# A change to a kernel

A Trainium2 kernel in Tile. Each change is traced through the code before it is run; then its result is given, and at the end why.

## The inputs

From the reference program:

~~~python
D_MODEL = 2048
BATCH = 1
SEQ = 256
DEPTH = 1
RWKV_WIDTH = 1024
RWKV_HEAD_DIM = 64
RWKV_HEADS = RWKV_WIDTH // RWKV_HEAD_DIM
DECAY_LORA = 64
ICLR_LORA = 64
GN_EPS = 64e-5
MOBA_WIDTH = 1024
MOBA_HEAD_DIM = 64
MOBA_HEADS = MOBA_WIDTH // MOBA_HEAD_DIM
MOBA_BLOCK = 256
MOBA_TOPK = 3
QUERY_CHUNK = 16
RMS_EPS = 1e-6
NEG_INF = -1e30
IN_SPLITS = (RWKV_WIDTH, RWKV_WIDTH, RWKV_WIDTH, RWKV_WIDTH, DECAY_LORA, ICLR_LORA,
             MOBA_WIDTH, MOBA_WIDTH, MOBA_WIDTH, MOBA_WIDTH, D_MODEL, D_MODEL)
IN_COLS = 4 * RWKV_WIDTH + DECAY_LORA + ICLR_LORA + 4 * MOBA_WIDTH + 2 * D_MODEL
kernel_name = "hybrid_rwkv7_moba_gated_block"
_first_inputs = setup_inputs
_narrow_inputs = setup_inputs
~~~

The reference program's inputs, by name, type and shape:

~~~text
x: float32 [1, 256, 2048]
norm_w: float32 [1, 2048]
w_in: float32 [1, 2048, 12416]
mu_r: float32 [1, 1024]
mu_k: float32 [1, 1024]
mu_v: float32 [1, 1024]
mu_w: float32 [1, 64]
mu_a: float32 [1, 64]
w0: float32 [1, 1024]
w_decay_up: float32 [1, 64, 1024]
a0: float32 [1, 1024]
w_iclr_up: float32 [1, 64, 1024]
k_k: float32 [1, 1024]
k_a: float32 [1, 1024]
r_k: float32 [1, 1024]
gn_w: float32 [1, 1024]
gn_b: float32 [1, 1024]
q_norm_w: float32 [1, 64]
k_norm_w: float32 [1, 64]
w_proj_rwkv: float32 [1, 1024, 2048]
w_proj_moba: float32 [1, 1024, 2048]
w_out: float32 [1, 2048, 2048]
~~~

## The kernel

This version passes the check below. Parts that the changes do not touch are left out, as marked.

~~~python
import math
from contextlib import ExitStack
import concourse.bass as bass
import concourse.tile as tile
from concourse import mybir
from concourse.masks import make_identity
from concourse._compat import with_exitstack
F32 = mybir.dt.float32
F32R = mybir.dt.float32r
BF16 = mybir.dt.bfloat16
U8 = mybir.dt.uint8
AF = mybir.ActivationFunctionType
ALU = mybir.AluOpType
AX = mybir.AxisListType
P = 128
D = 2048
S = 256
KT = D // P
IN_COLS = 12416
GN_EPS = 64e-5
RMS_EPS = 1e-6
LAM = math.exp(-0.5)
C_R, C_K, C_V, C_ZA, C_WD = 0, 1024, 2048, 3072, 4096
C_Q, C_KQ, C_VQ, C_ZB = 4224, 5248, 6272, 7296
C_GA, C_GB = 8320, 10368
PV_NORM, PV_MUR, PV_MUK, PV_MUV, PV_W0, PV_A0 = 0, 16, 24, 32, 40, 48
PV_KK, PV_KA, PV_RK, PV_GW, PV_GB = 56, 64, 72, 80, 88
PV_MUWA, PV_QN, PV_KN, PV_N = 96, 97, 98, 99
@with_exitstack
def tile_hybrid_block(ctx: ExitStack, tc: tile.TileContext, x, pv, wdu, wau,
                      w_in, w_pr, w_pm, w_out, out):
    nc = tc.nc
    act, dve, pool, pe, sp = nc.scalar, nc.vector, nc.gpsimd, nc.tensor, nc.sync
    cp = ctx.enter_context(tc.tile_pool(name="cp", bufs=1))
    wp = ctx.enter_context(tc.tile_pool(name="wp", bufs=2))
    sb = ctx.enter_context(tc.tile_pool(name="sb", bufs=1))
    dp = ctx.enter_context(tc.tile_pool(name="dp", bufs=1, space=bass.MemoryType.DRAM))
    pm = ctx.enter_context(tc.tile_pool(name="pm", bufs=4, space=bass.MemoryType.PSUM))
    psd = ctx.enter_context(tc.tile_pool(name="psd", bufs=4, space=bass.MemoryType.PSUM))
    cnt = [0]
    def nm(s):
        cnt[0] += 1
        return f"{s}_{cnt[0]}"
    def T(tag, shape, dt=F32, bufs=1):
        return sb.tile(shape, dt, tag=tag, name=nm(tag), bufs=bufs)
    def PSM():
        return pm.tile([P, 512], F32, tag="pm", name=nm("pm"))
    def PSS():
        return psd.tile([P, 512], F32, tag="ps", name=nm("ps"))
    def C(name, shape, dt=F32):
        return cp.tile(shape, dt, tag=name, name=name)
    def f32(ap):
        return ap.bitcast(F32)
    xs = [[T(t, [P, 1024]) for t in row] for row in (("k", "cs"), ("a", "kk"))]
    def load_x(c0, c1):
        for t in range(2):
            sp.dma_start(xs[t][c0 // 1024][:, c0 % 1024:(c1 - 1) % 1024 + 1],
                         x[t * P:(t + 1) * P, c0:c1])
    load_x(0, 512)
    epsr = C("epsr", [P, 1])
    pool.memset(epsr, RMS_EPS)
    ident = C("ident", [P, P])
    make_identity(nc, ident)
    PV = C("pv", [P, PV_N])
    pool.dma_start(PV, pv)
    warm = C("warm", [P, 1])
    act.activation(warm, epsr, AF.Sqrt)
    epsg = C("epsg", [P, 1])
    pool.memset(epsg, GN_EPS)
    m2 = C("m2", [P, 2, 64], U8)
    mq = C("mq", [P, 2, P], U8)
    mtmp = T("LL1", [P, 3, P])
    mone = T("sg", [P, P])
    pool.memset(mone, 1.0)
    for i, (step, op) in enumerate(((1, ALU.is_gt), (1, ALU.is_ge), (-1, ALU.is_ge))):
        pool.affine_select(mtmp[:, i, :], mone, pattern=[[step, P]], compare_op=op, fill=0.0, base=0,
                           channel_multiplier=-step)
    for i in range(2):
        for p in range(2):
            sl = slice(64 * p, 64 * p + 64)
            dve.tensor_copy(m2[sl, i, :], mtmp[sl, i, sl])
    dve.tensor_copy(mq[:, 1, :], mtmp[:, 2, :])
    dve.tensor_copy(mq[:, 0, :], mone)
    bones = C("bones", [P, P], F32R)
    pool.memset(mone, 0.0)
    pool.memset(mone[0:64, 0:64], 1.0)
    pool.memset(mone[64:128, 64:128], 1.0)
    dve.tensor_copy(bones, mone)
    sel2 = C("sel2", [P, 2])
    pool.memset(sel2, 0.0)
    pool.memset(sel2[0:64, 0:1], 1.0)
    pool.memset(sel2[64:128, 1:2], 1.0)
    rst = C("rst", [P, 16, 65], BF16)
    pool.memset(rst, 1.0)
    pool.memset(rst[:, :, 0:1], 0.0)
    omu = C("omu", [P, 25])
    dve.tensor_scalar(omu[:, 0:24], PV[:, PV_MUR:PV_MUR + 24], -1.0, 1.0, ALU.mult, ALU.add)
    dve.tensor_scalar(omu[:, 24:25], PV[:, PV_MUWA:PV_MUWA + 1], -1.0, 1.0, ALU.mult, ALU.add)
    LL = [T(f"LL{p}", [P, 4, 4, 2, 64]) for p in range(2)]
    X64 = T("X64", [P, 16, 64])
    for ap in (LL[0], LL[1], X64):
        pool.memset(ap, 0.0)
    xh = C("xh", [P, KT, S], F32R)
    xl = C("xl", [P, KT, S], F32R)
# ... lines 105 to 108 left out
    def turn_x(*js):
        for j in js:
            turned[j] = pt = PSS()
            for t in range(2):
                for i in range(2):
                    k = 2 * j + i
                    pe.transpose(pt[:, i * S + t * P:i * S + (t + 1) * P],
                                 xs[t][k // 8][:, (k % 8) * P:(k % 8 + 1) * P], ident)
    def scale_hi(j, i):
        k = 2 * j + i
        act.activation(xh[:, k, :], turned[j][:, i * S:(i + 1) * S], AF.Identity,
                       scale=PV[:, PV_NORM + k:PV_NORM + k + 1])
    def scale_lo(j, i):
        k = 2 * j + i
        dve.scalar_tensor_tensor(xl[:, k, :], turned[j][:, i * S:(i + 1) * S],
                                 PV[:, PV_NORM + k:PV_NORM + k + 1], f32(xh[:, k, :]),
                                 ALU.mult, ALU.subtract)
    sqd = T("ep", [P, 1024])
    def square_x(t, hf):
        act.activation(sqd, xs[t][hf], AF.Square, accum_out=ssx[:, t, hf:hf + 1])
    def rms_x():
        dve.tensor_reduce(rsx, ssx, AX.X, ALU.add)
        act.activation(rsx, rsx, AF.Sqrt, bias=epsr, scale=1.0 / D)
        dve.reciprocal(rsx, rsx)
        pt = PSS()
        for t in range(2):
            pe.transpose(pt[:, t * P:(t + 1) * P], rsx[:, t:t + 1].to_broadcast([P, P]), ident)
        dve.tensor_copy(rbc, pt[:, 0:S])
    rbc2 = rbc.rearrange("p (o t) -> p o t", o=1).to_broadcast([P, 2, S])
    def normed(o, ps):
        dve.tensor_tensor(o.rearrange("p (f t) -> p f t", f=2), ps.rearrange("p (f t) -> p f t", f=2),
                          rbc2, ALU.mult)
# ... lines 141 to 143 left out
    def add_side(gen, mark=None):
        queue.append((gen, mark))
    def step(q):
        while q:
            gen, mark = q[0]
            try:
                next(gen)
                return
            except StopIteration:
                q.pop(0)
                if mark:
                    done.add(mark)
    def step_urgent():
        for gen in list(urgent):
            try:
                next(gen)
            except StopIteration:
                urgent.remove(gen)
    def pump():
        step_urgent()
        step(queue)
    def drain(mark=None):
        while (queue or urgent) and (mark is None or mark not in done):
            step_urgent()
            step(queue)
    jobs = []
    def split_hi(job, i=None):
        if not i:
            job["hi"] = wp.tile([P, 1024], F32R, tag="hi", name=nm("hi"), bufs=3)
            job["src"] = job["raw"][:, job["hf"] * 1024:(job["hf"] + 1) * 1024]
        c = slice(0, 1024) if i is None else slice(512 * i, 512 * i + 512)
        act.activation(job["hi"][:, c], job["src"][:, c], AF.Copy)
    def split_lo(job, i=None):
        if not i:
            job["lo"] = wp.tile([P, 1024], F32R, tag="lo", name=nm("lo"), bufs=3)
        c = slice(0, 1024) if i is None else slice(512 * i, 512 * i + 512)
        dve.tensor_tensor(job["lo"][:, c], job["src"][:, c], f32(job["hi"][:, c]), ALU.subtract)
    loads = []
    def emit_load(j):
        wsrc, r0, nk, c0, w = loads[j]["spec"]
        raw = wp.tile([P, 2048], F32, tag="raw", name=nm("raw"), bufs=2)
        loads[j]["raw"] = raw
        rv = raw.rearrange("p (k c) -> p k c", k=nk)
        cuts = (0, 1, 2, 4) if j == 0 else (0, 2, 4) if j < 3 else (0, nk)
        for ka, kb in zip(cuts, cuts[1:]):
            if j == 2 and ka:
                load_x(1536, 2048)
            sp.dma_start(rv[:, ka:kb, :],
                         wsrc[r0 + ka * P:r0 + kb * P, c0:c0 + w].rearrange("(k p) c -> p k c", p=P))
        if j < 2:
            load_x(*((512, 1024), (1024, 1536))[j])
    def chunk(wsrc, c0, w, kts, mm, post, pre=None, acc=None):
        nk = 2048 // w
        st = {}
        for b in range(kts // nk):
            ld = dict(spec=(wsrc, b * nk * P, nk, c0, w))
            loads.append(ld)
            for hf in range(2):
                jobs.append(dict(ld=len(loads) - 1, hf=hf, st=st, mm=mm, k0=b * nk + hf * nk // 2,
                                 nk=nk // 2, w=w, last=kts - 1, first=(b == 0 and hf == 0),
                                 end=(b == kts // nk - 1 and hf == 1), post=post, pre=pre))
# ... lines 205 to 208 left out
        def ensure(j):
            while emitted[0] <= j and emitted[0] < len(loads):
                emit_load(emitted[0])
                emitted[0] += 1
# ... lines 213 to 232 left out
        def run(i):
            jb = jobs[i]
            if jb["first"] and jb["pre"]:
                jb["pre"]()
            jb["mm"](jb)
            if jb["end"]:
                jb["post"](jb["st"])
            pump()
# ... lines 241 to 260 left out
    def mm_fm(mh, ml):
# ... lines 262 to 278 left out
        return f
    def mm_tm(sh, sl, cuts=((0, 0, 512), (1, 0, 512)), done=None):
        def f(jb):
            st, w, nk = jb["st"], jb["w"], jb["nk"]
# ... lines 283 to 300 left out
    R = [dict(), dict()]
    wa = C("wa", [P, S])
    xx = C("xx", [P, 4, S], F32R)
    def shift_post(key, tag, g, mu0, o0):
        def post(st):
# ... lines 306 to 316 left out
            R[g][key] = o
        return post
    def wa_post(st):
        ps = T("qsq", [P, S])
        dve.tensor_tensor(ps, st["ps"][0][:, 0:S], rbc, ALU.mult)
        act.activation(wa, ps, AF.Identity, scale=omu[:, 24:25])
# ... lines 323 to 325 left out
        for i in range(2):
            src = wa[64 * i:64 * i + 64]
            for sl in (slice(0, 64), slice(64, 128)):
                act.activation(xx[sl, 2 * i, :], src, AF.Copy)
            for sl in (slice(0, 64), slice(64, 128)):
                dve.tensor_tensor(xx[sl, 2 * i + 1, :], src, f32(xx[64 * i:64 * i + 64, 2 * i, :]),
                                  ALU.subtract)
    def rsqrt_bc(n, eps_ap, scale):
        act.activation(n, n, AF.Sqrt, bias=eps_ap, scale=scale)
        dve.reciprocal(n, n)
    def head_sums(ps, parts, half):
        for i in range(2):
            fs = slice((2 * half + i) * S, (2 * half + i + 1) * S)
            for u in range(2):
                pe.matmul(ps[:, i * S:(i + 1) * S], bones, parts[u][:, fs], start=(u == 0),
                          stop=(u == 1))
    def rwkv_elem(g):
        r = R[g]
        lr = T("ep", [P, 2, 512])
        for i, src in enumerate((wdu, wau)):
            for sl in (slice(0, 64), slice(64, 128)):
                act.dma_start(lr[sl, i, :], src[:, g * 512:(g + 1) * 512])
        yield
        yield
        th = T("bk", [P, 2, 512], F32R)
        lw = T("lora", [P, 2, 512], F32R)
        act.activation(th[64:128], lr[64:128], AF.Copy)
        act.activation(lw[0:64], lr[0:64], AF.Copy)
        dve.tensor_tensor(lw[64:128], lr[64:128], f32(th[64:128]), ALU.subtract)
        yield
        sg = T("sg", [P, 4, 4, 65])
        a = T("a", [P, 4, S])
        pool.memset(sg[:, :, :, 0:1], 0.0)
        for half in range(2):
            pw, pa = PSS(), PSS()
            for i in range(2):
                fi = 2 * half + i
                col = 4 * g + fi
                fs = slice(fi * P, (fi + 1) * P)
                for j, ps in enumerate((pw, pa)):
                    o = ps[:, i * S:(i + 1) * S]
                    pe.matmul(o, lw[:, j, fs], xx[:, 2 * j, :], start=True, stop=False)
                    pe.matmul(o, lw[:, j, fs], xx[:, 2 * j + 1, :], start=False, stop=True)
                act.activation(sg[:, fi, :, 1:65],
                               pw[:, i * S:(i + 1) * S].rearrange("p (c t) -> p c t", c=4),
                               AF.Sigmoid, bias=PV[:, PV_W0 + col:PV_W0 + col + 1])
                act.activation(a[:, fi, :], pa[:, i * S:(i + 1) * S], AF.Sigmoid,
                               bias=PV[:, PV_A0 + col:PV_A0 + col + 1])
            yield
        cs = T("cs", [P, 16, 65])
        dve.tensor_tensor_scan(cs.rearrange("p a b -> p (a b)"), rst.rearrange("p a b -> p (a b)"),
                               sg.rearrange("p f c t -> p (f c t)"), 0.0, ALU.mult, ALU.add)
        yield
        cc = T("sg", [P, 16, 65])
        dve.tensor_tensor(cc, cs, cs[:, :, 32:33].to_broadcast([P, 16, 65]), ALU.subtract)
        yield
        ep = T("ep", [P, 4, 4, 65])
        em = T("cs", [P, 4, 4, 65])
        act.activation(ep.rearrange("p f c t -> p (f c) t"), cc, AF.Exp, scale=-LAM)
        act.activation(em.rearrange("p f c t -> p (f c) t"), cc, AF.Exp, scale=LAM)
        fac = T("fac", [P, 4, 3])
        dve.tensor_tensor(fac, ep[:, :, 0:3, 64], em[:, :, 1:4, 0], ALU.mult)
        r["fac"] = fac
        yield
        k = r["k"]
        kk = T("kk", [P, 4, S])
        sn = T("bk", [P, 2, 1024])
        sq = sn[:, 0, :].rearrange("p (f t) -> p f t", f=4)
        for fi in range(4):
# ... lines 395 to 398 left out
        yield
        pn = PSS()
        pn4 = pn[:, 0:16].rearrange("p (c f e) -> p c f e", c=2, f=4)
        for c in range(2):
            for fi in range(4):
                pe.matmul(pn4[:, c, fi, :], sq[:, fi, c * P:(c + 1) * P], sel2, start=True, stop=True)
        n = T("n", [P, 16])
        act.activation(n, pn[:, 0:16], AF.Sqrt)
# ... lines 407 to 411 left out
        yield
        for half in range(2):
            pb = PSS()
            for i in range(2):
                fi = 2 * half + i
                for c in range(2):
                    pe.transpose(pb[:, i * S + c * P:i * S + (c + 1) * P],
                                 nx[:, c * 8 + 2 * fi:c * 8 + 2 * fi + 2, :].rearrange(
                                     "p a b -> p (a b)"), ident)
            v = kk[:, 2 * half:2 * half + 2, :].rearrange("p f t -> p (f t)")
            dve.tensor_tensor(v, v, pb, ALU.mult)
        yield
        ar = T("ar", [P, 4, 4, 2, 64])
        r["ar"], r["ep"] = ar, ep
        kk4 = kk.rearrange("p f (c t) -> p f c t", c=4)
        dve.tensor_tensor(ar[:, :, :, 0, :], kk4, ep[:, :, :, 0:64], ALU.mult)
        t1 = sq
        for fi in range(4):
            col = 4 * g + fi
            dve.tensor_scalar(t1[:, fi, :], a[:, fi, :], -1.0, PV[:, PV_KA + col:PV_KA + col + 1],
                              ALU.add, ALU.mult)
        yield
        dve.scalar_tensor_tensor(k, t1, 1.0, k, ALU.add, ALU.mult)
        yield
        dve.scalar_tensor_tensor(a, kk, -1.0, a, ALU.mult, ALU.mult)
        yield
        bk = T("bk", [P, 4, 4, 2, 64])
        r["bk"] = bk
        a4 = a.rearrange("p f (c t) -> p f c t", c=4)
        k4 = k.rearrange("p f (c t) -> p f c t", c=4)
        for p in range(2):
            sl = slice(64 * p, 64 * p + 64)
            dve.tensor_tensor(bk[sl, :, :, p, :], a4[sl], em[sl, :, :, 1:65], ALU.mult)
            pool.tensor_tensor(bk[sl, :, :, 1 - p, :], k4[sl], em[sl, :, :, 1:65], ALU.mult)
            yield
    def rwkv_r(g):
        r = R[g]
        rr, k, ep, ar, bk = r["r"], r["k"], r["ep"], r["ar"], r["bk"]
        dve.tensor_tensor(ar[:, :, :, 1, :], rr.rearrange("p f (c t) -> p f c t", c=4),
                          ep[:, :, :, 1:65], ALU.mult)
        yield
        for fi in range(4):
            col = 4 * g + fi
            dve.scalar_tensor_tensor(rr[:, fi, :], rr[:, fi, :], PV[:, PV_RK + col:PV_RK + col + 1],
                                     k[:, fi, :], ALU.mult, ALU.mult)
        yield
        rv = rr.rearrange("p f t -> p (f t)")
        rh, rl = T("a", [P, 1024], F32R), T("cs", [P, 1024], F32R)
        act.activation(rh, rv, AF.Copy)
        dve.tensor_tensor(rl, rv, f32(rh), ALU.subtract)
        r["rr"] = (rh, rl)
        yield
        for fi in range(4):
            pss = [PSS() for _ in range(2)]
            for c in range(4):
                for p in range(2):
                    sl = slice(64 * p, 64 * p + 64)
                    pe.matmul(pss[p][:, c * P:(c + 1) * P],
                              bk[sl, fi, c].rearrange("p a t -> p (a t)"),
                              ar[sl, fi, c].rearrange("p a t -> p (a t)"), start=True, stop=True)
            for p in range(2):
                dve.copy_predicated(
                    LL[p][:, fi].rearrange("p c a t -> p c (a t)"),
                    m2.rearrange("p a t -> p (a t)").rearrange("p (o t) -> p o t", o=1)
                    .to_broadcast([P, 4, P]),
                    pss[p].rearrange("p (c t) -> p c t", c=4))
            yield
        G = T("sg", [64, 32, 32])
        gd = dp.tile([4, 4, 4, 32, 32], F32, tag="gd", name=nm("gd"))
        for b in range(4):
            h = b % 2
            for fi in range(4):
                act.dma_start(gd[b, fi].rearrange("c s t -> s c t"),
                              LL[b // 2][32 * b:32 * b + 32, fi, :, 0, 32 * h:32 * h + 32])
        act.dma_start(G, gd.rearrange("b f c s t -> (b f c) s t"))
        Ti = T("kk", [64, 32, 32])
        pool.memset(Ti, 0.0)
        pool.memset(Ti.rearrange("p a b -> p (a b)")[:, 0:1024:33], 1.0)
        r["G"], r["Ti"] = G, Ti
    def inverse(g):
        r = R[g]
        G, Ti = r["G"], r["Ti"]
        for j in range(31):
            nt = 31 - j
            tmp = T("tmp", [64, 256], bufs=2)
            tv = tmp[:, 0:nt * (j + 1)].rearrange("p (t s) -> p t s", t=nt)
            gcol = G[:, j, j + 1:32].rearrange("p (t o) -> p t o", o=1)
            trow = Ti[:, j:j + 1, 0:j + 1]
            dve.tensor_tensor(tv, gcol.to_broadcast([64, nt, j + 1]),
                              trow.to_broadcast([64, nt, j + 1]), ALU.mult)
            dst = Ti[:, j + 1:32, 0:j + 1]
            dve.tensor_tensor(dst, dst, tv, ALU.add)
            if j % 2:
                yield
        td = dp.tile([4, 16, 32, 32], F32, tag="td", name=nm("td"))
        act.dma_start(td.rearrange("b h t s -> (b h) t s"), Ti)
        DB = T("cs", [P, 2, 16, 32])
        Dn = DB[:, 0]
        r["DB"] = DB
        for b in range(4):
            act.dma_start(Dn[32 * b:32 * b + 32], td[b].rearrange("h t s -> t h s"))
        for _ in range(5):
            yield
    def merge(g):
        r = R[g]
        Dn, BT = r["DB"][:, 0], r["DB"][:, 1]
        for b in range(4):
            dve.transpose(X64[32 * b:32 * b + 32, :, 32 * (b % 2):32 * (b % 2) + 32],
                          Dn[32 * b:32 * b + 32])
        yield
        part = [(i, slice(64 * i, 64 * i + 32), slice(64 * i + 32, 64 * i + 64)) for i in range(2)]
        pbt = [PSS() for _ in range(2)]
        for hc in range(16):
            for i, lo, hi in part:
                pe.matmul(pbt[i][hi, hc * 32:hc * 32 + 32], LL[i][lo, hc // 4, hc % 4, 0, 32:64],
                          Dn[lo, hc, :], start=True, stop=True)
        for i, lo, hi in part:
            act.activation(BT[hi].rearrange("p a b -> p (a b)"), pbt[i][hi, :], AF.Copy)
        yield
        px = [PSS() for _ in range(2)]
        for hc in range(16):
            for i, lo, hi in part:
                pe.matmul(px[i][lo, hc * 32:hc * 32 + 32], BT[hi, hc, :], X64[hi, hc, 32:64],
                          start=True, stop=True)
        for i, lo, hi in part:
            act.activation(X64[lo, :, 32:64], px[i][lo, :].rearrange("p (a b) -> p a b", b=32),
                           AF.Copy)
        yield
    yaT = C("yaT", [P, 8, S])
    def rwkv_tr(g):
        r = R[g]
        v, bk, rr = r["v"], r["bk"], r["r"]
        UV = T("UV", [P, 4, 2, 4, 64])
        BK = T("BK", [P, 3, 512])
        r["UV"], r["BK"] = UV, BK
        pool.memset(UV[0:64, :, 0], 0.0)
        pool.memset(UV[64:128, :, 1], 0.0)
        for cp_ in range(2):
            ps = PSS()
            for fi in range(4):
                pe.transpose(ps[:, fi * P:(fi + 1) * P], v[:, fi, cp_ * P:(cp_ + 1) * P], ident)
            p4 = ps.rearrange("q (f p e) -> q f p e", f=4, p=2)
            for cc in range(2):
                sl = slice(64 * cc, 64 * cc + 64)
                for p in range(2):
                    so = slice(64 - 64 * p, 128 - 64 * p)
                    act.activation(UV[so, 2 * cp_ + cc, p], p4[sl, :, p, :], AF.Copy)
            yield
        for half in range(2):
            ps = PSS()
            fs = slice(2 * half, 2 * half + 2)
            head_sums(ps, r["rr"], half)
            ya = yaT[:, 4 * g + 2 * half:4 * g + 2 * half + 2, :]
            dve.tensor_tensor(ya.rearrange("p f t -> p (f t)"),
                              v[:, fs, :].rearrange("p f t -> p (f t)"), ps, ALU.mult)
            for i in range(2):
                col = 4 * g + 2 * half + i
                dve.tensor_scalar(ya[:, i, :], ya[:, i, :], PV[:, PV_GB + col:PV_GB + col + 1], None,
                                  ALU.add)
            yield
        for c in range(3):
            ps = PSS()
            for fi in range(4):
                pe.transpose(ps[:, fi * P:(fi + 1) * P],
                             bk[:, fi, c].rearrange("p a t -> p (a t)"), ident)
            act.activation(BK[:, c, :], ps, AF.Copy)
            yield
    def zipped(a, b):
        live = [a, b]
        while live:
            for x in list(live):
                try:
                    next(x)
                except StopIteration:
                    live.remove(x)
            if live:
                yield
    def rwkv_mid(g):
        yield
        yield from zipped(inverse(g), rwkv_tr(g))
        yield from merge(g)
    def chunk_sums(ps, c0, c, which, UV, ar, St):
        for fi in range(4):
            for p in range(2):
                pe.matmul(ps[64 * p:64 * p + 64, c0 + 64 * fi:c0 + 64 * fi + 64],
                          LL[p][:, fi, c, which, :], UV[:, c, p, fi, :], start=(fi == 0),
                          stop=(c == 0), skip_group_check=True)
        if c:
            for fi in range(4):
                for p in range(2):
                    sl = slice(64 * p, 64 * p + 64)
                    pe.matmul(ps[sl, c0 + 64 * fi:c0 + 64 * fi + 64], ar[sl, fi, c, which, :],
                              St[sl, fi, :], start=False, stop=True, skip_group_check=True)
    def rwkv_v(g):
        r = R[g]
        ar, UV, BK, fac = r["ar"], r["UV"], r["BK"], r["fac"]
        heads = [(p, fi, slice(64 * p, 64 * p + 64), slice(64 * fi, 64 * fi + 64))
                 for fi in range(4) for p in range(2)]
        St = None
        for c in range(4):
            ps = PSS()
            Zs = T("Zs", [P, 256])
            chunk_sums(ps, 0, c, 0, UV, ar, St)
            act.activation(Zs, ps[:, 0:256], AF.Copy)
            yield
            ps = PSS()
            for p, fi, sl, cols in heads:
                pe.matmul(ps[sl, cols], X64[sl, fi * 4 + c, :], Zs[sl, cols], start=True, stop=True)
            for p in range(2):
                sl = slice(64 * p, 64 * p + 64)
                act.activation(UV[sl, c, p], ps[sl, 0:256].rearrange("q (f e) -> q f e", f=4),
                               AF.Copy)
            yield
            nSt = None
            if c < 3:
                ps = PSS()
                for p, fi, sl, cols in heads:
                    pe.matmul(ps[sl, cols], BK[:, c, fi * P + 64 * p:fi * P + 64 * p + 64],
                              UV[:, c, p, fi, :], start=True, stop=True)
                nSt = T("St", [P, 4, 64], bufs=2)
                ps4 = ps[:, 0:256].rearrange("p (f v) -> p f v", f=4)
                if c:
                    dve.tensor_tensor(nSt, St, ps4, ALU.add)
                    ps4 = nSt
                dve.tensor_tensor(nSt, ps4, fac[:, :, c:c + 1].to_broadcast([P, 4, 64]), ALU.mult)
            if c % 2 == 0:
                py = PSS()
            chunk_sums(py, (c % 2) * 256, c, 1, UV, ar, St)
            St = nSt
            if c % 2:
                urgent.append(group_norm(g, c // 2, py))
            yield
    def group_norm(g, cp_, py):
        py8 = py.rearrange("p (h e) -> p h e", h=8)
        st = T("st", [P, 2, 8])
        def bc(ap, n=P, h=8):
            return ap.rearrange("p (h o) -> p h o", o=1).to_broadcast([n, h, 64])
        dve.tensor_reduce(st[:, 0, :], py8, AX.X, ALU.add)
        dve.tensor_scalar(st[:, 0, :], st[:, 0, :], 1.0 / 64, None, ALU.mult)
        YY = T("a", [P, 2, 8, 64])
        Y, y2 = YY[:, 0], YY[:, 1]
        dve.tensor_tensor(Y, py8, bc(st[:, 0, :]), ALU.subtract)
        act.activation(y2, Y, AF.Square)
        yield
        dve.tensor_reduce(st[:, 1, :], y2, AX.X, ALU.add)
        rsqrt_bc(st[:, 1, :], epsg, 1.0 / 64)
        yield
        Yt = y2.rearrange("p (f q) e -> p f q e", f=4)
        for p in range(2):
            for cc in range(2):
                sl, so = slice(64 * p, 64 * p + 64), slice(64 * cc, 64 * cc + 64)
                dve.tensor_tensor(Yt[so, :, p, :], Y[sl, 4 * cc:4 * cc + 4, :],
                                  bc(st[sl, 1, 4 * cc:4 * cc + 4], 64, 4), ALU.mult)
        yield
        yield
        ps = PSS()
        Yf = y2.rearrange("p h e -> p (h e)")
        for fi in range(4):
            pe.transpose(ps[:, fi * P:(fi + 1) * P], Yf[:, fi * P:(fi + 1) * P], ident)
        for fi in range(4):
            ya = yaT[:, 4 * g + fi, cp_ * P:(cp_ + 1) * P]
            dve.scalar_tensor_tensor(ya, ps[:, fi * P:(fi + 1) * P],
                                     PV[:, PV_GW + 4 * g + fi:PV_GW + 4 * g + fi + 1], ya,
                                     ALU.mult, ALU.add)
        yield
    M = [dict(), dict()]
    oT = C("oT", [P, 8, S])
    def qk_post(key, g):
        tag = ("qn", "kn")["qk".index(key)]
        def trans(qn):
            qT = T(tag, [P, 4, S])
            M[g][key] = qT
            w = PV[:, PV_QN:PV_QN + 1] if key == "q" else PV[:, PV_KN:PV_KN + 1]
            yield
            yield
            yield
            for half in range(2):
                ps = PSS()
                for i in range(2):
                    fi = 2 * half + i
                    for t in range(2):
                        pe.transpose(ps[:, i * S + t * P:i * S + (t + 1) * P],
                                     qn[:, t, fi * P:(fi + 1) * P], ident)
                act.activation(qT[:, 2 * half:2 * half + 2, :].rearrange("p f t -> p (f t)"), ps,
                               AF.Identity, scale=w)
            yield
        def post(st):
# ... lines 699 to 713 left out
            urgent.append(trans(qn))
        return post
    def vq_post(g):
        def post(st):
            vq = T("vq", [P, 2, 512])
            for t in range(2):
                act.activation(vq[:, t, :], st["ps"][t], AF.Identity, scale=rsx[:, t:t + 1])
            M[g]["v"] = vq
        return post
    def moba(g):
        q, k, v = M[g]["q"], M[g]["k"], M[g]["v"]
        smt = [T(t, [P, 2, 512]) for t in ("sg", "cs")]
        for ap in smt:
            pool.memset(ap, -1e30)
        yield
        prs = T("bk", [P, 2, 2, 512])
        pts = T("ar", [P, 2, 2, 4, P])
        us = [dict(u=u, nh=2 if u else 4, nk=S if u else P) for u in range(3)]
        halves = [slice(0, 64), slice(64, 128)]
        po = []
        def logits(w):
            u, nh, nk = w["u"], w["nh"], w["nk"]
            pss = [PSS() for _ in range(2)]
            for i in range(nh):
                fi = i if u == 0 else 2 * (u - 1) + i
                for p, rows in enumerate(halves):
                    pe.matmul(pss[p][:, i * nk:(i + 1) * nk],
                              q[rows, fi, 0:P] if u == 0 else q[rows, fi, P:S],
                              k[rows, fi, 0:nk], start=True, stop=True)
            if u == 0:
                mask = mq[:, 1:2, :].to_broadcast([P, 4, P])
            else:
                mask = mq.rearrange("p a t -> p (a t)").rearrange(
                    "p (o t) -> p o t", o=1).to_broadcast([P, 2, S])
# ... lines 748 to 761 left out
        def normal(w, p):
            nh, nk, sums, Pr = w["nh"], w["nk"], w["sum"][p], w["Pr"][p]
            dve.reciprocal(sums[:, 0:nh], sums[:, 0:nh])
            dve.tensor_tensor(Pr, Pr, sums[:, 0:nh].rearrange(
                "p (h o) -> p h o", o=1).to_broadcast([P, nh, nk]), ALU.mult)
        def turn(w, p):
            ps = PSS()
            for i in range(4):
                pe.transpose(ps[:, i * P:(i + 1) * P],
                             prs[:, w["u"] % 2, p, i * P:(i + 1) * P], ident)
            act.activation(pts[:, w["u"] % 2, p].rearrange("p a t -> p (a t)"), ps, AF.Copy)
        def pv(w):
            u = w["u"]
            pt = pts[:, u % 2]
            if u < 2:
                po.append(PSS())
            o = po[-1]
            for i in range(4 if u == 0 else 2):
# ... lines 780 to 806 left out
    def gate_post(key, i):
        def post(st):
            if not gates:
                for tag, n in (("LL0", 4), ("LL1", 4), ("X64", 2), ("UV", 4), ("a", 2)):
                    gt = T(tag, [P, n, 512])
                    gslots.extend(gt[:, u, :] for u in range(n))
            for j in range(2):
                gt = gslots.pop(0)
                normed(gt, st["ps"][j])
                act.activation(gt, gt, AF.Sigmoid)
                gates[key, 2 * i + j] = gt
        return post
    ysp = {}
    zsil = {}
    def z_post(key, i, tag):
        def post(st):
            zs = T(tag, [P, 2, 512])
            zsil[key, i] = zs
            for j in range(2):
                sg = T("qsq", [P, 512])
                normed(zs[:, j, :], st["ps"][j])
                act.activation(sg, zs[:, j, :], AF.Sigmoid)
                dve.tensor_tensor(zs[:, j, :], zs[:, j, :], sg, ALU.mult)
        return post
# ... lines 831 to 848 left out
    def fm_y(key):
        return mm_fm(lambda k: ysp[key, "h"][k // 4][:, k % 4, :],
                     lambda k: ysp[key, "l"][k // 4][:, k % 4, :])
    mrg = {}
    def pb_post(i):
        def post(st):
            mt = T(("ar", "sg")[i % 2], [P, 2, 512])
            for j in range(2):
                m1 = mt[:, j, :]
                dve.tensor_tensor(m1, gates["b", 2 * i + j], st["ps"][j], ALU.mult)
                mrg[i, j] = m1
        return post
    mh_t, ml_t = [], []
    def pa_post(i):
        def post(st):
            if not mh_t:
                mh_t.append(cp.tile([P, KT, S], F32R, tag="xh", name="mgh"))
                ml_t.append(cp.tile([P, KT, S], F32R, tag="xl", name="mgl"))
            mt = T(("cs", "kk")[i % 2], [P, 2, 512])
            for j in range(2):
                m = mt[:, j, :]
# ... lines 870 to 873 left out
                lv = ml_t[0][:, f0:f0 + 2, :].rearrange("p f t -> p (f t)")
                act.activation(hv, m, AF.Copy)
                dve.tensor_tensor(lv, m, f32(hv), ALU.subtract)
        return post
    def out_pre(i, st_x):
        def pre():
            xt = T(("k", "r")[i % 2], [P, 2, 512])
            for t in range(2):
                xr = xt[:, t, :]
                act.dma_start(xr, x[t * P:(t + 1) * P, i * 512:(i + 1) * 512])
                st_x[t] = xr
        return pre
    def out_done(i, st_x):
        def done(ps, t, ca, cb):
            o = st_x[t][:, ca:cb]
            dve.tensor_tensor(o, o, ps, ALU.add)
            (act if t and not ca else sp).dma_start(
                out[t * P:(t + 1) * P, i * 512 + ca:i * 512 + cb], o)
        return done
    def out_mm(cuts, done):
        return lambda jb: mm_tm(mh_t[0], ml_t[0], cuts, done)(jb)
    def then(post, *gens):
        def f(st):
            post(st)
            for gen, mark in gens:
                add_side(gen, mark)
        return f
    def need(mark):
        return lambda: drain(mark)
    def with_need(mark, post):
        def f(st):
            drain(mark)
            post(st)
        return f
    for g in range(2):
        c = 512 * g
        chunk(w_in, C_K + c, 512, KT, fm_x, shift_post("k", "k", g, PV_MUK, 8))
        post = shift_post("r", "r", g, PV_MUR, 0)
        if g == 0:
            chunk(w_in, C_WD, 128, KT, fm_x, then(wa_post, (rwkv_elem(0), "e0")))
        else:
            post = then(post, (rwkv_elem(1), "e1"))
        chunk(w_in, C_R + c, 512, KT, fm_x, then(post, (rwkv_r(g), f"r{g}")))
        vp = then(shift_post("v", "v", g, PV_MUV, 16), (rwkv_mid(g), f"i{g}"), (rwkv_v(g), f"v{g}"))
        chunk(w_in, C_V + c, 512, KT, fm_x, with_need("v0", vp) if g else vp)
        qp = qk_post("q", g)
        chunk(w_in, C_Q + c, 512, KT, tm_x, with_need("m0", qp) if g else qp)
        chunk(w_in, C_KQ + c, 512, KT, tm_x, qk_post("k", g))
        chunk(w_in, C_VQ + c, 512, KT, tm_x, then(vq_post(g), (moba(g), f"m{g}")))
# ... lines 923 to 929 left out
    for ki, key in enumerate("ab"):
        for i in range(4):
            chunk(w_in, (C_GA if key == "a" else C_GB) + 512 * i, 512, KT, fm_x,
                  with_need("v1", gate_post(key, i)))
    for i in range(4):
        chunk(w_pm, 512 * i, 512, 8, fm_y("b"), pb_post(i), pre=need("y"))
        chunk(w_pr, 512 * i, 512, 8, fm_y("a"), pa_post(i))
    for i in range(4):
        sx = {}
        cuts = ((0, 0, 512), (1, 0, 256), (1, 256, 512)) if i == 3 else ((0, 0, 512), (1, 0, 512))
        chunk(w_out, 512 * i, 512, KT, out_mm(cuts, out_done(i, sx)), lambda st: None,
              pre=out_pre(i, sx))
    run_jobs(2)
    drain()
_W = ["w_in", "w_proj_rwkv", "w_proj_moba", "w_out"]
def kernel(**inputs):
    import numpy as np
    import concourse.bacc as bacc
    from concourse.bass_utils import run_bass_kernel_spmd
    a = {k: np.ascontiguousarray(v) for k, v in inputs.items()}
    def cols(name):
        return a[name].reshape(-1, P).T
    pv = np.concatenate(
        [cols(n) for n in ("norm_w", "mu_r", "mu_k", "mu_v", "w0", "a0", "k_k", "k_a", "r_k",
                            "gn_w", "gn_b")]
        + [np.concatenate([a["mu_w"].reshape(-1), a["mu_a"].reshape(-1)]).reshape(P, 1)]
        + [np.concatenate([a[n].reshape(-1)] * 2).reshape(P, 1) for n in ("q_norm_w", "k_norm_w")],
        axis=1)
    feeds = {
        "x": a["x"].reshape(S, D),
        "pv": np.ascontiguousarray(pv),
        "w_decay_up": a["w_decay_up"].reshape(64, 1024),
        "w_iclr_up": a["w_iclr_up"].reshape(64, 1024),
        "w_in": a["w_in"].reshape(D, IN_COLS),
        "w_proj_rwkv": a["w_proj_rwkv"].reshape(1024, D),
        "w_proj_moba": a["w_proj_moba"].reshape(1024, D),
        "w_out": a["w_out"].reshape(D, D),
    }
    nc = bacc.Bacc("TRN2", target_bir_lowering=False, num_devices=1)
    arrays, args = {}, []
    for name, v in feeds.items():
        arrays[f"in_{name}_dram"] = v
        args.append(nc.dram_tensor(f"in_{name}_dram", v.shape, mybir.dt.from_np(v.dtype),
                                   kind="ExternalInput").ap())
    args.append(nc.dram_tensor("out_0_dram", (S, D), F32, kind="ExternalOutput").ap())
    with tile.TileContext(nc, schedule_with_timeline_sim=True) as tc:
        tile_hybrid_block(tc, *args)
    r = run_bass_kernel_spmd(nc, [arrays], core_ids=[0])
    return r.results[0]["out_0_dram"].reshape(1, S, D)
~~~

## The check

Each version is built for the chip and then run in the instruction-level simulator with its race detector on. The run must end, and the outputs must be finite and agree with the reference within bounds. A version can fail by a data race, a semaphore race, a deadlock, NaN or inf, wrong values, a read of memory that it has not written, or a refusal by the build. The simulator fills memory that was never written with NaN and refuses most reads of bytes that still belong to an earlier tile. Tile gives a tile its slot at its first write; tiles of one tag take their slots in the order in which the code first writes them, while other ready work may be reordered; a deadlock over slots is found when the kernel is built.

## Change 1, to the kernel above

~~~diff
--- before.py
+++ after.py
@@ -67,7 +67,7 @@
     act.activation(warm, epsr, AF.Sqrt)
     epsg = C("epsg", [P, 1])
     pool.memset(epsg, GN_EPS)
-    m2 = C("m2", [P, 2, 64], U8)
+    m2 = C("m2", [P, 3, 64], U8)
     mq = C("mq", [P, 2, P], U8)
     mtmp = T("LL1", [P, 3, P])
     mone = T("sg", [P, P])
@@ -79,6 +79,8 @@
         for p in range(2):
             sl = slice(64 * p, 64 * p + 64)
             dve.tensor_copy(m2[sl, i, :], mtmp[sl, i, sl])
+            if i == 0:
+                dve.tensor_copy(m2[sl, 2, :], mtmp[sl, 0, sl])
     dve.tensor_copy(mq[:, 1, :], mtmp[:, 2, :])
     dve.tensor_copy(mq[:, 0, :], mone)
     bones = C("bones", [P, P], F32R)
@@ -421,10 +423,13 @@
             v = kk[:, 2 * half:2 * half + 2, :].rearrange("p f t -> p (f t)")
             dve.tensor_tensor(v, v, pb, ALU.mult)
         yield
-        ar = T("ar", [P, 4, 4, 2, 64])
+        ar = T("ar", [P, 4, 4, 3, 64])
         r["ar"], r["ep"] = ar, ep
         kk4 = kk.rearrange("p f (c t) -> p f c t", c=4)
-        dve.tensor_tensor(ar[:, :, :, 0, :], kk4, ep[:, :, :, 0:64], ALU.mult)
+        for p in range(2):
+            sl = slice(64 * p, 64 * p + 64)
+            (pool if p else dve).tensor_tensor(ar[sl, :, :, 2 * p, :], kk4[sl], ep[sl, :, :, 0:64],
+                                               ALU.mult)
         t1 = sq
         for fi in range(4):
             col = 4 * g + fi
@@ -468,11 +473,12 @@
                     sl = slice(64 * p, 64 * p + 64)
                     pe.matmul(pss[p][:, c * P:(c + 1) * P],
                               bk[sl, fi, c].rearrange("p a t -> p (a t)"),
-                              ar[sl, fi, c].rearrange("p a t -> p (a t)"), start=True, stop=True)
+                              ar[sl, fi, c, p:p + 2].rearrange("p a t -> p (a t)"),
+                              start=True, stop=True)
             for p in range(2):
                 dve.copy_predicated(
                     LL[p][:, fi].rearrange("p c a t -> p c (a t)"),
-                    m2.rearrange("p a t -> p (a t)").rearrange("p (o t) -> p o t", o=1)
+                    m2[:, p:p + 2].rearrange("p a t -> p (a t)").rearrange("p (o t) -> p o t", o=1)
                     .to_broadcast([P, 4, P]),
                     pss[p].rearrange("p (c t) -> p c t", c=4))
             yield
@@ -482,7 +488,7 @@
             h = b % 2
             for fi in range(4):
                 act.dma_start(gd[b, fi].rearrange("c s t -> s c t"),
-                              LL[b // 2][32 * b:32 * b + 32, fi, :, 0, 32 * h:32 * h + 32])
+                              LL[b // 2][32 * b:32 * b + 32, fi, :, b // 2, 32 * h:32 * h + 32])
         act.dma_start(G, gd.rearrange("b f c s t -> (b f c) s t"))
         Ti = T("kk", [64, 32, 32])
         pool.memset(Ti, 0.0)
@@ -523,7 +529,7 @@
         pbt = [PSS() for _ in range(2)]
         for hc in range(16):
             for i, lo, hi in part:
-                pe.matmul(pbt[i][hi, hc * 32:hc * 32 + 32], LL[i][lo, hc // 4, hc % 4, 0, 32:64],
+                pe.matmul(pbt[i][hi, hc * 32:hc * 32 + 32], LL[i][lo, hc // 4, hc % 4, i, 32:64],
                           Dn[lo, hc, :], start=True, stop=True)
         for i, lo, hi in part:
             act.activation(BT[hi].rearrange("p a b -> p (a b)"), pbt[i][hi, :], AF.Copy)
@@ -544,8 +550,6 @@
         UV = T("UV", [P, 4, 2, 4, 64])
         BK = T("BK", [P, 3, 512])
         r["UV"], r["BK"] = UV, BK
-        pool.memset(UV[0:64, :, 0], 0.0)
-        pool.memset(UV[64:128, :, 1], 0.0)
         for cp_ in range(2):
             ps = PSS()
             for fi in range(4):
@@ -590,54 +594,55 @@
         yield
         yield from zipped(inverse(g), rwkv_tr(g))
         yield from merge(g)
-    def chunk_sums(ps, c0, c, which, UV, ar, St):
-        for fi in range(4):
-            for p in range(2):
-                pe.matmul(ps[64 * p:64 * p + 64, c0 + 64 * fi:c0 + 64 * fi + 64],
-                          LL[p][:, fi, c, which, :], UV[:, c, p, fi, :], start=(fi == 0),
-                          stop=(c == 0), skip_group_check=True)
-        if c:
-            for fi in range(4):
-                for p in range(2):
-                    sl = slice(64 * p, 64 * p + 64)
-                    pe.matmul(ps[sl, c0 + 64 * fi:c0 + 64 * fi + 64], ar[sl, fi, c, which, :],
-                              St[sl, fi, :], start=False, stop=True, skip_group_check=True)
     def rwkv_v(g):
         r = R[g]
         ar, UV, BK, fac = r["ar"], r["UV"], r["BK"], r["fac"]
-        heads = [(p, fi, slice(64 * p, 64 * p + 64), slice(64 * fi, 64 * fi + 64))
-                 for fi in range(4) for p in range(2)]
+        heads = [(p, fi, slice(64 * p, 64 * p + 64), slice(64 - 64 * p, 128 - 64 * p),
+                  slice(64 * fi, 64 * fi + 64)) for fi in range(4) for p in range(2)]
         St = None
         for c in range(4):
-            ps = PSS()
+            ps = [PSS() for _ in range(2)]
+            for p, fi, sl, so, cols in heads:
+                pe.matmul(ps[p][:, cols], LL[p][so, fi, c].rearrange("q a t -> q (a t)"),
+                          UV[so, c, p, fi, :], start=(fi == 0), stop=(c == 0),
+                          skip_group_check=True)
+            if c:
+                for p, fi, sl, so, cols in heads:
+                    pe.matmul(ps[p][:, cols], ar[sl, fi, c, p:p + 2].rearrange("q a t -> q (a t)"),
+                              St[sl, fi, :], start=False, stop=True, skip_group_check=True)
             Zs = T("Zs", [P, 256])
-            chunk_sums(ps, 0, c, 0, UV, ar, St)
-            act.activation(Zs, ps[:, 0:256], AF.Copy)
-            yield
-            ps = PSS()
-            for p, fi, sl, cols in heads:
-                pe.matmul(ps[sl, cols], X64[sl, fi * 4 + c, :], Zs[sl, cols], start=True, stop=True)
             for p in range(2):
                 sl = slice(64 * p, 64 * p + 64)
-                act.activation(UV[sl, c, p], ps[sl, 0:256].rearrange("q (f e) -> q f e", f=4),
-                               AF.Copy)
+                act.activation(Zs[sl, :], ps[p][sl, 0:256], AF.Copy)
+            yield
+            px, pk = ps[0][:, 256:512], ps[1][:, 256:512]
+            for p, fi, sl, so, cols in heads:
+                pe.matmul(px[sl, cols], X64[sl, fi * 4 + c, :], Zs[sl, cols], start=False, stop=True,
+                          skip_group_check=True)
+            for p in range(2):
+                sl = slice(64 * p, 64 * p + 64)
+                act.activation(UV[sl, c, p], px[sl].rearrange("q (f e) -> q f e", f=4), AF.Copy)
             yield
             nSt = None
             if c < 3:
-                ps = PSS()
-                for p, fi, sl, cols in heads:
-                    pe.matmul(ps[sl, cols], BK[:, c, fi * P + 64 * p:fi * P + 64 * p + 64],
-                              UV[:, c, p, fi, :], start=True, stop=True)
+                for p, fi, sl, so, cols in heads:
+                    pe.matmul(pk[sl, cols], BK[:, c, fi * P + 64 * p:fi * P + 64 * p + 64],
+                              UV[:, c, p, fi, :], start=False, stop=True, skip_group_check=True)
                 nSt = T("St", [P, 4, 64], bufs=2)
-                ps4 = ps[:, 0:256].rearrange("p (f v) -> p f v", f=4)
+                ps4 = pk.rearrange("p (f v) -> p f v", f=4)
                 if c:
                     dve.tensor_tensor(nSt, St, ps4, ALU.add)
                     ps4 = nSt
                 dve.tensor_tensor(nSt, ps4, fac[:, :, c:c + 1].to_broadcast([P, 4, 64]), ALU.mult)
+            St = nSt
+            for p, fi, sl, so, cols in heads:
+                pe.matmul(ps[p][so, cols], LL[p][sl, fi, c, 1 - p, :], UV[sl, c, p, fi, :],
+                          start=False, stop=True, skip_group_check=True)
             if c % 2 == 0:
-                py = PSS()
-            chunk_sums(py, (c % 2) * 256, c, 1, UV, ar, St)
-            St = nSt
+                py = T(("cs", "sg")[c // 2], [P, 512])
+            for p in range(2):
+                so = slice(64 - 64 * p, 128 - 64 * p)
+                act.activation(py[so, (c % 2) * 256:(c % 2) * 256 + 256], ps[p][so, 0:256], AF.Copy)
             if c % 2:
                 urgent.append(group_norm(g, c // 2, py))
             yield
@@ -659,7 +664,7 @@
         Yt = y2.rearrange("p (f q) e -> p f q e", f=4)
         for p in range(2):
             for cc in range(2):
-                sl, so = slice(64 * p, 64 * p + 64), slice(64 * cc, 64 * cc + 64)
+                sl, so = slice(64 - 64 * p, 128 - 64 * p), slice(64 * cc, 64 * cc + 64)
                 dve.tensor_tensor(Yt[so, :, p, :], Y[sl, 4 * cc:4 * cc + 4, :],
                                   bc(st[sl, 1, 4 * cc:4 * cc + 4], 64, 4), ALU.mult)
         yield
@@ -965,7 +970,7 @@
         "w_proj_moba": a["w_proj_moba"].reshape(1024, D),
         "w_out": a["w_out"].reshape(D, D),
     }
-    nc = bacc.Bacc("TRN2", target_bir_lowering=False, num_devices=1)
+    nc = bacc.Bacc("TRN2", target_bir_lowering=False, num_devices=1, dynamic_dma_scratch_size=8192)
     arrays, args = {}, []
     for name, v in feeds.items():
         arrays[f"in_{name}_dram"] = v
~~~

### Trace

1. The hunks in order.
- `m2` grows to [P,3,64] U8; slot 2 copies `mtmp[sl,0,sl]`.
- `ar` grows to [P,4,4,3,64]; the kk·ep product goes to slot `2*p` of half p, and half 1 runs on `pool`.
- `rwkv_r`: the matmul reads `ar[sl,fi,c,p:p+2]`, the mask is `m2[:,p:p+2]`.
- The `gd` DMA reads slot `b//2` of `LL`; `merge` reads slot `i`.
- Two `UV` memsets go.
- `chunk_sums` goes; `rwkv_v` uses two `PSS()` banks per chunk, with `px`, `pk` as their columns 256:512; `py` moves to SBUF tags "cs", "sg".
- `group_norm` reads half `64-64p` of `Y`, `st`.
- DMA scratch is set to 8192.

2. Layout. Call A = kk·ep, R = r·ep. `rwkv_r` writes slot 1 on all partitions. Half 0 has slot 0 = A, slot 1 = R; half 1 has slot 1 = R, slot 2 = A. Reads `p:p+2` give (A,R) for p=0 and (R,A) for p=1, never `ar[0:64,...,2]` or `ar[64:128,...,0]`. Masks: p=0 gets (gt, ge), p=1 gets (ge, gt), so A keeps the strict mask. In `LL[p]`, A is slot p and R slot 1-p; the `gd` index `b//2` and the `merge` index `i` both select A. The `pool.tensor_tensor` has SBUF operands only, all starting at partition 64.

3. Stale `LL` bytes? `copy_predicated` leaves masked entries at the memset zeros. Each slot of each `LL[p]` keeps one mask for g=0 and g=1, so the zeros persist.

4. Removed memsets: is unwritten `UV` read? `rwkv_tr` writes `UV[so, c, p]` for c = 0..3 (v). The first new matmul reads only `UV[so,c,p,fi,:]`. `UV[sl,c,p]` (u) is written from `px` before the `BK` matmul reads all 128 rows and before the last matmul reads `UV[sl,...]`. Every read is covered; Tile orders them through the tile.

5. Arithmetic. `bk[sl,...,p]` is b, so rows `sl` of `LL[p]` are b rows and rows `so` are k rows. The first matmul contracts k rows with v; the output partitions are (a,t), so slot p lands on `sl` (Z) and slot 1-p on `so` (Y). The old Z also contracted b rows with zeroed u, adding nothing. The `St` matmul adds A·St on `sl` and R·St on `so`; it is written before `St = nSt`, so it uses the old state. The last matmul adds `LL[p][sl,...,1-p,:]` (b rows, R) times u on `so`. Y of head p sits on `so`, and `group_norm` now reads `64-64p`. `st` is per partition and follows. The sums match the old ones.

6. Written-bits. The Trainium skill, "PSUM — Partial Sum Buffer", states that a first matmul clears bits over the whole 2 KiB bank on the quadrants it writes, and that a later matmul without the flag overwrites where the bit is clear. At fi=0, `ps[p][:, 0:64]` has M=128 and `start=True`: all four quadrants of all 512 columns are cleared. fi=1..3 overwrite columns 64:256 and set bits. `St` and final matmuls then add. `px[sl, cols]` writes bank 0, columns 256+64fi, quadrants of `sl`, each once per chunk on clear bits: overwrite. `pk` is the same in bank 1, for c = 0..2. No second `start=True` touches the banks. Values hold if the matmuls run in order without collision.

7. Row tiles in one bank. The same page warns that different row tiles may not write one bank at once, that this raises the collision error or gives wrong sums, and that software must synchronise them. Tile gives two TensorE instructions queue order only. For c=1, bank `ps[0]`: the first loop has operands on `so` = partitions 64:128, output [0:128, 64fi:64fi+64]. The `if c:` loop has operands `ar[sl]`, `St[sl]` on partitions 0:64, with the same output region. So row tile 64 and row tile 0 both write bank 0, all quadrants, same columns. The queue is: (0,0),(1,0),...,(0,3),(1,3) of loop one, then (0,0) of loop two. The last loop-one write to `ps[0]` has rows 64:128. Next comes `ps[1]` with rows 0:64, then `ps[0]` with rows 0:64. Is there a semaphore between them? Loop two waits on `St` from VectorE and on `ar`; that `St` derives from chunk 0's `pk`, not from loop one of chunk 1. No other engine reads `ps[0]` until the `Zs` copy after both loops. Nothing ties the start of the row-0 write to completion of the row-64 write. `ps[1]` has the mirror case, rows 0:64 then 64:128. c=0 skips the loop; c=1,2,3 hit it for both g.

8. Does the old code share this? Old `chunk_sums` followed full-128-row matmuls with 64-row ones, and its 64-row writes with p=0 and p=1 went to different quadrants. No pair of disjoint row tiles met in one bank × quadrant. `rwkv_r` and `merge` give each row tile its own bank. The new pair has no counterpart there.

9. Other new TensorE pairs. `px`: p=0 rows 0:64 to quadrants 0-1, p=1 rows 64:128 to quadrants 2-3, as in the old code, and it follows the `Zs` read, which waits for both loops. The final write `ps[0][64:128]` has rows 0:64 and shares quadrants 2-3 of bank 0 with `px` of p=1 (rows 64:128); it needs `UV[sl]`, copied by ScalarE from `px` after those matmuls, so a semaphore chain lies between. In bank 1 the final write follows the 128-row `pk` matmuls and VectorE's read of `pk`, and Tile serialises the two engines within one tile.

10. Slots. `ps` holds two of the four "ps" slots over two yields; `trans` and `group_norm` take one at a time and release it before their next yield, apart from old `py`, which is gone. `py` on "cs" follows `rl` and `DB`, both last read before `rwkv_v`; "sg" follows `G`, done in `inverse`. `group_norm` reads `py` in its first segment, run by `step_urgent` before `step(queue)` reaches `moba`'s memsets on "sg" and "cs". No cycle shows. [P,512] fp32 is 2048 bytes, under the tags' sizes.

11. Space. Tag "ar" grows from 8192 to 12288 bytes per partition and `m2` by 64; the scratch shrinks from 16 KiB to 8192, which frees more. The one printed GpSimd DMA is the `PV` load. The total cannot be formed, since tiles in qk_post and y_split are left out.

12. Weighing. Layout, initialisation, written-bits and slots close. The fault left is step 7: from c=1 of g=0, two disjoint row tiles accumulate into one bank × quadrant with queue order only, and this is so on every schedule unless an unrelated wait happens to fall between. A build refusal over the mixed-row group would come earlier, but no printed line shows one. The forecast is a PSUM bank conflict; a pass is the alternative if the detector counts queue order as enough for this pair.

Verdict before the run: it fails with a data race (chance of passing: 40 in 100).

### Result

The version failed with a data race.

~~~text
PsumBankConflict: PSUM bank conflict (core 0): PE WRITE(ps_311_2329) and the earlier PE WRITE(ps_311_2329) both use PSUM bank 6, partitions 0-31, and nothing orders them: the earlier instruction is PE instruction #1429 and engine PE is only synchronized with PE instructions through #1390. PSUM collision: two Tensor Engine matmuls from different row tiles (stationary operands at SBUF partitions 64 and 0, tiling mode 64x128) write the same PSUM bank quadrant (partitions 0-127 and 0-127) without ordering. The PE array runs different row tiles of one tiling mode concurrently; on trn2 this is NRT error 1004 (PSUM_COLLISION) at 4 or more fp32 columns per matmul and silently wrong sums at 1-2 columns.
Prior Instruction I-2337 :  PE Matmult out=[dt.float32@ps_311_2329_set+192:[[512, 128], [1, 64]]] in=[dt.float32@UV_178_1426_set+131776:[[2048, 64], [1, 64]], dt.float32@LL0_7_122_set+132736:[[2048, 64], [1, 128]]] start_tensor_calc=False stop_tensor_calc=False tile_size=(64, 128) tile_position=(64, 0) 
Current Instruction I-2339 :  PE Matmult out=[dt.float32@ps_311_2329_set:[[512, 128], [1, 64]]] in=[dt.float32@St_306_2286_set:[[256, 64], [1, 64]], dt.float32@ar_116_1025_set+192:[[3072, 64], [1, 128]]] start_tensor_calc=False stop_tensor_calc=True tile_size=(64, 128) tile_position=(0, 0) 
~~~

## Trying a fix

Step 7 found it. Prior I-2337 is the `UV[so]` matmul of c=1, fi=3, p=0 (column 192) at row tile 64; current I-2339 is the `St` matmul at row tile 0. Contracting all 128 rows, with `u` zeroed again, removes the pair without another bank.

~~~diff
--- before.py
+++ after.py
@@ -551,4 +551,6 @@
         BK = T("BK", [P, 3, 512])
         r["UV"], r["BK"] = UV, BK
+        pool.memset(UV[0:64, :, 0], 0.0)
+        pool.memset(UV[64:128, :, 1], 0.0)
         for cp_ in range(2):
             ps = PSS()
@@ -604,6 +606,6 @@
             ps = [PSS() for _ in range(2)]
             for p, fi, sl, so, cols in heads:
-                pe.matmul(ps[p][:, cols], LL[p][so, fi, c].rearrange("q a t -> q (a t)"),
-                          UV[so, c, p, fi, :], start=(fi == 0), stop=(c == 0),
+                pe.matmul(ps[p][:, cols], LL[p][:, fi, c].rearrange("q a t -> q (a t)"),
+                          UV[:, c, p, fi, :], start=(fi == 0), stop=(c == 0),
                           skip_group_check=True)
             if c:
~~~

The first loop becomes a full-row matmul, and 64-row `St` matmuls follow it as in the old `chunk_sums`. The b rows meet zeroed `u`, so they add nothing, and the real `u` of the chunk enters Y only in the last loop. No tile grows. The main risk is a second row-tile pair, where `px` of p=1 and the final write of p=0 share quadrants; ScalarE's read of `px` should order them. Values after c=1 are also untried. Chance of passing: 82 in 100.

The patched version passed the check.

The run confirms that full-row matmuls followed by the `St` matmuls pass the detector, and that the values agree; the patched version was not run on a chip. It cures the fault: no two different row tiles are left unordered on one bank and quadrant there. It gives up the removal of the two `UV` memsets and the half-row contraction. Separate banks for the `St` matmuls, with an add, would be another place.

## Why change 1 failed

The Trainium skill, "PSUM — Partial Sum Buffer", states the rule: different row tiles may not write one bank at once, and software must order them. Queue order alone does not. At 64 columns per matmul an overlap on a chip gives error 1004; not run.

In the old `chunk_sums` the `St` matmul followed 128-row matmuls over `UV[:, c, p, fi, :]` and wrote only its own half `ps[sl, ...]`, so two 64-row tiles never shared a quadrant.

The trace in hindsight. Step 7 decided it and named the pair that the run reported.

Step 9 is false at the last chunk: "the final write follows the 128-row `pk` matmuls and VectorE's read of `pk`" holds for c = 0..2 only, since `if c < 3` skips them at c=3.

The first build went through, which settles step 10's slot cycle, step 11's space total (left open over left-out tiles) and step 12's refusal. The detector does not accept queue order here. The patched version ran to the end and passed, so the layout and sums of step 5 and the written-bits of step 6 hold with the first loop widened to all rows; the half-row form was not run to the end. No second fault showed.

To carry over. When a change lets matmuls of fewer than 128 rows write one PSUM tile, accumulating or not, list for each matmul the partitions of its operands and the quadrants it writes. Two different row tiles of one tiling mode on one bank and quadrant need a semaphore chain or an explicit drain between them, a shared row tile, another tiling mode for one of them (full-row operands, as in the patch), or separate banks or quadrants.
